# Filler matmuls that keep the tensor engine's clock up across the norm tails, the delta-net inversion and the merge

A Trainium2 kernel in raw Bass, reviewed for correctness before it was run.

## The reference

~~~python
import math
import jax, jax.numpy as jnp
from jax import lax
import numpy as np
D_MODEL = 1024
BATCH = 1
SEQ = 256
DEPTH = 2
GRID_W = 64
CTX_LEN = 256
EPS = 1e-6
N_MOD = 9
DN_HEADS = 4
DN_HEAD_DIM = 128
DN_WIDTH = DN_HEADS * DN_HEAD_DIM
CONV_WIDTH = 3
DN_CHUNK = 64
DIFF_HEADS = 4
DIFF_QK_DIM = 64
DIFF_V_DIM = 2 * DIFF_QK_DIM
DIFF_WIDTH = DIFF_HEADS * DIFF_V_DIM
Q_BLOCK = 128
ROPE_BASE = 10000.0
RET_HEADS = 8
RET_KEY_DIM = D_MODEL // RET_HEADS
RET_VALUE_DIM = 2 * RET_KEY_DIM
RET_V_WIDTH = RET_HEADS * RET_VALUE_DIM
RET_CHUNK = 64
D_FF = 2816
N_AB_LAYERS = (DEPTH + 1) // 2
N_RET_LAYERS = DEPTH // 2
AB_SIZES = [DN_WIDTH] * 4 + [2 * DN_HEADS] * 2 + [DIFF_WIDTH] * 3
AB_IN = sum(AB_SIZES)
RET_SIZES = [RET_HEADS * RET_KEY_DIM] * 2 + [RET_V_WIDTH] * 2
RET_IN = sum(RET_SIZES)
kernel_name = "hybrid_deltanet_diffattn_retention_macaron_dit"
F32 = jnp.float32
def rms_norm(x, w=None):
    xf = x.astype(F32)
    y = xf * lax.rsqrt(jnp.mean(xf * xf, axis=-1, keepdims=True) + EPS)
    if w is not None:
        y = y * w.astype(F32)
    return y.astype(x.dtype)
def l2norm(t):
    return t * lax.rsqrt(jnp.sum(t * t, axis=-1, keepdims=True) + EPS)
def split_cols(p, sizes):
    return jnp.split(p, [int(s) for s in np.cumsum(sizes)[:-1]], axis=-1)
def to_heads(t, n):
    B, L, _ = t.shape
    return t.reshape(B, L, n, -1).transpose(0, 2, 1, 3)
def ada_in(x, g, m, s):
    return rms_norm(x, g) * (1 + m[:, 3 * s + 1][:, None, :]) + m[:, 3 * s][:, None, :]
def ada_gate(m, s):
    return m[:, 3 * s + 2][:, None, :]
def swiglu(h, w_in, w_out):
    g, u = jnp.split(h @ w_in, 2, axis=-1)
    return (jax.nn.silu(g) * u) @ w_out
def rotate_half(x):
    x1, x2 = jnp.split(x, 2, axis=-1)
    return jnp.concatenate([-x2, x1], axis=-1)
def rope(x, ang):
    cos = jnp.concatenate([jnp.cos(ang)] * 2, axis=-1)
    sin = jnp.concatenate([jnp.sin(ang)] * 2, axis=-1)
    return x * cos + rotate_half(x) * sin
def axial_angles(L):
    rows = L // GRID_W
    r, cidx = jnp.meshgrid(jnp.arange(rows), jnp.arange(GRID_W), indexing='ij')
    axis_dim = DIFF_QK_DIM // 2
    inv = ROPE_BASE ** (-jnp.arange(0, axis_dim, 2, dtype=F32) / axis_dim)
    return (r.reshape(-1).astype(F32)[:, None] * inv, cidx.reshape(-1).astype(F32)[:, None] * inv)
def axial_rope(x, ang_r, ang_c):
    xr, xc = jnp.split(x, 2, axis=-1)
    return jnp.concatenate([rope(xr, ang_r), rope(xc, ang_c)], axis=-1)
def short_conv(u, w):
    k = w.shape[0]
    return lax.conv_general_dilated(u, w.astype(u.dtype)[:, None, :], window_strides=(1,),
                                    padding=[(k // 2, k // 2)],
                                    dimension_numbers=('NWC', 'WIO', 'NWC'),
                                    feature_group_count=u.shape[-1])
def two_pass(fn, ctx_seqs, lat_seqs, S0):
    outs_c, outs_l = [], []
    for d in range(2):
        f = (lambda t: jnp.flip(t, 2)) if d == 1 else (lambda t: t)
        oc, S = fn(d, [f(t) for t in ctx_seqs], S0)
        ol, _ = fn(d, [f(t) for t in lat_seqs], S)
        outs_c.append(f(oc))
        outs_l.append(f(ol))
    return outs_c[0] + outs_c[1], outs_l[0] + outs_l[1]
def gated_delta_chunked(q, k, v, log_a, beta, S0):
    B, H, L, _ = q.shape
    dv = v.shape[-1]
    C = DN_CHUNK
    n = L // C
    q, k, v = (t.reshape(B, H, n, C, t.shape[-1]) for t in (q, k, v))
    log_a, beta = (t.reshape(B, H, n, C) for t in (log_a, beta))
    g = jnp.cumsum(log_a, axis=-1)
    tril = jnp.tril(jnp.ones((C, C), bool))
    strict = jnp.tril(jnp.ones((C, C), bool), -1)
    gamma = jnp.exp(jnp.where(tril, g[..., :, None] - g[..., None, :], -jnp.inf))
    kb = k * beta[..., None]
    lower = jnp.where(strict, jnp.einsum('bhnid,bhnjd->bhnij', kb, k) * gamma, 0.0)
    tmat = lower + jnp.eye(C, dtype=lower.dtype)
    solve = lambda rhs: lax.linalg.triangular_solve(tmat, rhs, left_side=True, lower=True,
                                                    unit_diagonal=True)
    u = solve(v * beta[..., None])
    w = solve(kb * jnp.exp(g)[..., None])
    qk = jnp.einsum('bhnid,bhnjd->bhnij', q, k) * gamma
    def step(S, inp):
        q_i, k_i, u_i, w_i, g_i, qk_i = inp
        v_new = u_i - jnp.einsum('bhcd,bhde->bhce', w_i, S)
        o = (jnp.einsum('bhcd,bhde->bhce', q_i * jnp.exp(g_i)[..., None], S)
             + jnp.einsum('bhij,bhje->bhie', qk_i, v_new))
        g_last = g_i[..., -1:]
        S = (S * jnp.exp(g_last)[..., None]
             + jnp.einsum('bhcd,bhce->bhde', k_i * jnp.exp(g_last - g_i)[..., None], v_new))
        return S, o
    xs = tuple(jnp.moveaxis(t, 2, 0) for t in (q, k, u, w, g, qk))
    S, o = lax.scan(step, S0, xs)
    return jnp.moveaxis(o, 0, 2).reshape(B, H, L, dv), S
def retention_chunked(q, k, v, log_gamma, S0):
    B, H, L, _ = q.shape
    dv = v.shape[-1]
    C = RET_CHUNK
    n = L // C
    q, k, v = (t.reshape(B, H, n, C, t.shape[-1]) for t in (q, k, v))
    pos = jnp.arange(C, dtype=F32)
    lg = log_gamma[:, None]
    tril = jnp.tril(jnp.ones((C, C), bool))
    dec = jnp.exp(jnp.where(tril, (pos[:, None] - pos[None, :]) * lg[:, :, None], -jnp.inf))
    o_inner = jnp.einsum('bhnij,bhnje->bhnie',
                         jnp.einsum('bhnid,bhnjd->bhnij', q, k) * dec[:, None], v)
    q_dec = jnp.exp(lg * (pos + 1))[:, :, None]
    k_dec = jnp.exp(lg * (C - 1 - pos))[:, :, None]
    c_dec = jnp.exp(log_gamma * C)[:, None, None]
    def step(S, inp):
        q_i, k_i, v_i, o_i = inp
        o = o_i + jnp.einsum('bhcd,bhde->bhce', q_i, S) * q_dec
        S = S * c_dec + jnp.einsum('bhcd,bhce->bhde', k_i * k_dec, v_i)
        return S, o
    xs = tuple(jnp.moveaxis(t, 2, 0) for t in (q, k, v, o_inner))
    S, o = lax.scan(step, S0, xs)
    return jnp.moveaxis(o, 0, 2).reshape(B, H, L, dv), S
def diff_attend(q, k, v, lam_full):
    s = jnp.einsum('bhmqd,bhmkd->bhmqk', q, k) * DIFF_QK_DIM ** -0.5
    p = jax.nn.softmax(s, axis=-1)
    return jnp.einsum('bhqk,bhkd->bhqd', p[:, :, 0] - lam_full * p[:, :, 1], v)
def ab_mixer(hc, hl, w_in, conv_w, A_log, dt_bias, dn_norm_w, lam, subln_w, w_out,
             layer_idx, with_ctx_out):
    pc = split_cols(hc @ w_in, AB_SIZES)
    pl = split_cols(hl @ w_in, AB_SIZES)
    B, L, _ = hl.shape
    A_log = A_log.astype(F32)
    dt_bias = dt_bias.astype(F32)
    def dn_seqs(p):
        q, k, v, _, a, b = p[:6]
        qkv = jax.nn.silu(short_conv(jnp.concatenate([q, k, v], axis=-1), conv_w)).astype(F32)
        q, k, v = (to_heads(t, DN_HEADS) for t in jnp.split(qkv, 3, axis=-1))
        q = l2norm(q) * DN_HEAD_DIM ** -0.5
        k = l2norm(k)
        Bs, Ls, _ = a.shape
        a = a.astype(F32).reshape(Bs, Ls, 2, DN_HEADS)
        b = b.astype(F32).reshape(Bs, Ls, 2, DN_HEADS)
        log_a = (-jnp.exp(A_log) * jax.nn.softplus(a + dt_bias)).transpose(0, 3, 1, 2)
        beta = jax.nn.sigmoid(b).transpose(0, 3, 1, 2)
        return [q, k, v, log_a, beta]
    S0 = jnp.zeros((B, DN_HEADS, DN_HEAD_DIM, DN_HEAD_DIM), F32)
    dn_fn = lambda d, s, S: gated_delta_chunked(s[0], s[1], s[2], s[3][..., d], s[4][..., d], S)
    dn_c, dn_l = two_pass(dn_fn, dn_seqs(pc), dn_seqs(pl), S0)
    def dn_merge(o, z):
        Bs, H, Ls, dv = o.shape
        y = rms_norm(o.transpose(0, 2, 1, 3), dn_norm_w) * jax.nn.silu(z.astype(F32)).reshape(Bs, Ls, H, dv)
        return y.reshape(Bs, Ls, H * dv)
    lambda_init = 0.8 - 0.6 * math.exp(-0.3 * layer_idx)
    lamf = lam.astype(F32)
    lam_full = jnp.exp(jnp.sum(lamf[0] * lamf[1])) - jnp.exp(jnp.sum(lamf[2] * lamf[3])) + lambda_init
    def diff_qkv(p):
        q, k, v = p[6:]
        Bs, Ls, _ = q.shape
        q, k = (t.astype(F32).reshape(Bs, Ls, DIFF_HEADS, 2, DIFF_QK_DIM).transpose(0, 2, 3, 1, 4)
                for t in (q, k))
        return q, k, to_heads(v, DIFF_HEADS).astype(F32)
    def diff_merge(o):
        Bs, H, Ls, dv = o.shape
        return (rms_norm(o, subln_w) * (1 - lambda_init)).transpose(0, 2, 1, 3).reshape(Bs, Ls, H * dv)
    qc, kc, vc = diff_qkv(pc)
    ql, kl, vl = diff_qkv(pl)
    ang_r, ang_c = axial_angles(L)
    ql, kl = axial_rope(ql, ang_r, ang_c), axial_rope(kl, ang_r, ang_c)
    k_all = jnp.concatenate([kc, kl], axis=3)
    v_all = jnp.concatenate([vc, vl], axis=2)
    nb = L // Q_BLOCK
    qb = jnp.moveaxis(ql.reshape(B, DIFF_HEADS, 2, nb, Q_BLOCK, DIFF_QK_DIM), 3, 0)
    ol = lax.map(lambda qi: diff_attend(qi, k_all, v_all, lam_full), qb)
    ol = jnp.moveaxis(ol, 0, 2).reshape(B, DIFF_HEADS, L, DIFF_V_DIM)
    y_l = jnp.concatenate([dn_merge(dn_l, pl[3]), diff_merge(ol)], axis=-1).astype(hl.dtype) @ w_out
    if not with_ctx_out:
        return None, y_l
    oc = diff_attend(qc, kc, vc, lam_full)
    y_c = jnp.concatenate([dn_merge(dn_c, pc[3]), diff_merge(oc)], axis=-1).astype(hc.dtype) @ w_out
    return y_c, y_l
def ret_mixer(hc, hl, w_in, decay_logit, w_out, with_ctx_out):
    def stream(h, rotate):
        q, k, v, g = split_cols(h @ w_in, RET_SIZES)
        q, k, v = (to_heads(t, RET_HEADS).astype(F32) for t in (q, k, v))
        if rotate:
            inv = ROPE_BASE ** (-jnp.linspace(0.0, 1.0, RET_KEY_DIM // 2, dtype=F32))
            ang = jnp.arange(h.shape[1], dtype=F32)[:, None] * inv
            q, k = rope(q, ang), rope(k, ang)
        return [q, k * RET_KEY_DIM ** -0.5, v], g
    sc, gc = stream(hc, False)
    sl, gl = stream(hl, True)
    log_gamma = jax.nn.log_sigmoid(decay_logit.astype(F32))
    S0 = jnp.zeros((hl.shape[0], RET_HEADS, RET_KEY_DIM, RET_VALUE_DIM), F32)
    ret_fn = lambda d, s, S: retention_chunked(s[0], s[1], s[2], log_gamma[d], S)
    oc, ol = two_pass(ret_fn, sc, sl, S0)
    def merge(o, g, dtype):
        Bs, H, Ls, dv = o.shape
        y = rms_norm(o.transpose(0, 2, 1, 3)).reshape(Bs, Ls, H * dv) * jax.nn.silu(g.astype(F32))
        return y.astype(dtype) @ w_out
    y_l = merge(ol, gl, hl.dtype)
    if not with_ctx_out:
        return None, y_l
    return merge(oc, gc, hc.dtype), y_l
def setup_inputs(seed: int = 0) -> dict:
    key = jax.random.key(seed)
    ks = jax.random.split(key, 24)
    nrm = lambda k, shape, s: jax.random.normal(k, shape, F32) * s
    x = nrm(ks[0], (BATCH, SEQ, D_MODEL), 1.0)
    c = nrm(ks[1], (BATCH, D_MODEL), 1.0)
    ctx = nrm(ks[2], (BATCH, CTX_LEN, D_MODEL), 1.0)
    c_ctx = nrm(ks[3], (D_MODEL,), 1.0)
    ada_w = nrm(ks[4], (DEPTH, D_MODEL, N_MOD * D_MODEL), D_MODEL ** -0.5)
    ada_b = nrm(ks[5], (DEPTH, N_MOD * D_MODEL), 0.01)
    norm_w = 1.0 + nrm(ks[6], (DEPTH, 3, D_MODEL), 0.02)
    final_norm_w = 1.0 + nrm(ks[7], (D_MODEL,), 0.02)
    ffn_w_in = nrm(ks[8], (DEPTH, 2, D_MODEL, 2 * D_FF), D_MODEL ** -0.5)
    ffn_w_out = nrm(ks[9], (DEPTH, 2, D_FF, D_MODEL), D_FF ** -0.5)
    ab_w_in = nrm(ks[10], (N_AB_LAYERS, D_MODEL, AB_IN), D_MODEL ** -0.5)
    ab_conv_w = nrm(ks[11], (N_AB_LAYERS, CONV_WIDTH, 3 * DN_WIDTH), CONV_WIDTH ** -0.5)
    dn_A_log = jnp.log(jax.random.uniform(ks[12], (N_AB_LAYERS, 2, DN_HEADS), F32, 1.0, 16.0))
    dt = jnp.exp(jax.random.uniform(ks[13], (N_AB_LAYERS, 2, DN_HEADS), F32,
                                    math.log(1e-3), math.log(1e-1)))
    dn_dt_bias = dt + jnp.log(-jnp.expm1(-dt))
    dn_norm_w = 1.0 + nrm(ks[14], (N_AB_LAYERS, DN_HEAD_DIM), 0.02)
    diff_lambda = nrm(ks[15], (N_AB_LAYERS, 4, DIFF_QK_DIM), 0.1)
    diff_subln_w = 1.0 + nrm(ks[16], (N_AB_LAYERS, DIFF_V_DIM), 0.02)
    ab_w_out = nrm(ks[17], (N_AB_LAYERS, DN_WIDTH + DIFF_WIDTH, D_MODEL), (DN_WIDTH + DIFF_WIDTH) ** -0.5)
    ret_w_in = nrm(ks[18], (N_RET_LAYERS, D_MODEL, RET_IN), D_MODEL ** -0.5)
    base_logit = jnp.asarray(np.log(2.0 ** (5.0 + np.arange(RET_HEADS)) - 1.0).astype(np.float32))
    ret_decay_logit = base_logit + nrm(ks[19], (N_RET_LAYERS, 2, RET_HEADS), 0.1)
    ret_w_out = nrm(ks[20], (N_RET_LAYERS, RET_V_WIDTH, D_MODEL), RET_V_WIDTH ** -0.5)
    return {"x": x, "c": c, "ctx": ctx, "c_ctx": c_ctx, "ada_w": ada_w, "ada_b": ada_b,
            "norm_w": norm_w, "final_norm_w": final_norm_w, "ffn_w_in": ffn_w_in,
            "ffn_w_out": ffn_w_out, "ab_w_in": ab_w_in, "ab_conv_w": ab_conv_w,
            "dn_A_log": dn_A_log, "dn_dt_bias": dn_dt_bias, "dn_norm_w": dn_norm_w,
            "diff_lambda": diff_lambda, "diff_subln_w": diff_subln_w, "ab_w_out": ab_w_out,
            "ret_w_in": ret_w_in, "ret_decay_logit": ret_decay_logit, "ret_w_out": ret_w_out}
def reference(x, c, ctx, c_ctx, ada_w, ada_b, norm_w, final_norm_w, ffn_w_in, ffn_w_out,
              ab_w_in, ab_conv_w, dn_A_log, dn_dt_bias, dn_norm_w, diff_lambda, diff_subln_w,
              ab_w_out, ret_w_in, ret_decay_logit, ret_w_out):
    xc = ctx
    s_lat = jax.nn.silu(c)
    s_ctx = jax.nn.silu(c_ctx)[None]
    for l in range(DEPTH):
        last = l == DEPTH - 1
        m_lat = (s_lat @ ada_w[l] + ada_b[l]).reshape(-1, N_MOD, D_MODEL)
        m_ctx = (s_ctx @ ada_w[l] + ada_b[l]).reshape(1, N_MOD, D_MODEL)
        x = x + 0.5 * ada_gate(m_lat, 0) * swiglu(ada_in(x, norm_w[l, 0], m_lat, 0), ffn_w_in[l, 0], ffn_w_out[l, 0])
        xc = xc + 0.5 * ada_gate(m_ctx, 0) * swiglu(ada_in(xc, norm_w[l, 0], m_ctx, 0), ffn_w_in[l, 0], ffn_w_out[l, 0])
        hl = ada_in(x, norm_w[l, 1], m_lat, 1)
        hc = ada_in(xc, norm_w[l, 1], m_ctx, 1)
        i = l // 2
        if l % 2 == 0:
            yc, yl = ab_mixer(hc, hl, ab_w_in[i], ab_conv_w[i], dn_A_log[i], dn_dt_bias[i],
                              dn_norm_w[i], diff_lambda[i], diff_subln_w[i], ab_w_out[i],
                              l, not last)
        else:
            yc, yl = ret_mixer(hc, hl, ret_w_in[i], ret_decay_logit[i], ret_w_out[i], not last)
        x = x + ada_gate(m_lat, 1) * yl
        x = x + 0.5 * ada_gate(m_lat, 2) * swiglu(ada_in(x, norm_w[l, 2], m_lat, 2), ffn_w_in[l, 1], ffn_w_out[l, 1])
        if not last:
            xc = xc + ada_gate(m_ctx, 1) * yc
            xc = xc + 0.5 * ada_gate(m_ctx, 2) * swiglu(ada_in(xc, norm_w[l, 2], m_ctx, 2), ffn_w_in[l, 1], ffn_w_out[l, 1])
    return rms_norm(x, final_norm_w)
_drawn_inputs = setup_inputs
def setup_inputs(seed=0):
    import zlib
    import numpy as np
    out = dict(_drawn_inputs(seed))
    spreads = {}
    factors = {}
    for name, (base, spread) in spreads.items():
        noise = np.random.default_rng([zlib.crc32(name.encode()), seed]).standard_normal(out[name].shape)
        drawn = base * np.exp(spread * noise) if base else spread * noise
        out[name] = __import__('jax').numpy.asarray(drawn.astype(out[name].dtype))
    for name, factor in factors.items():
        out[name] = (out[name] * factor).astype(out[name].dtype)
    return out
~~~

## The kernel before

This version passed the check below.

Parts that the change does not touch are left out, as marked.

~~~python
import math
import numpy as np
import concourse.bass as bass
from concourse import mybir
F32 = mybir.dt.float32
F32R = mybir.dt.float32r
BF16 = mybir.dt.bfloat16
ALU = mybir.AluOpType
ACT = mybir.ActivationFunctionType
AX = mybir.AxisListType
P = 128
D = 1024
KD = D // P
SEQ = 256
T = 2 * SEQ
NT = T // P
FF = 2816
NF = FF // P
FA, FB = 12, 10
DNH, DFH, RH = 4, 4, 8
EPS = 1e-6
LAMBDA_INIT = 0.8 - 0.6 * math.exp(0.0)
NADA = 2 * 9 * KD
CTX, LAT = slice(0, SEQ), slice(SEQ, T)
NEG = -1.0e30
LEVELS = 7
C_ID, C_ONE, C_TRIF, C_TRIB, C_CUTF, C_CUTB, C_ROTD, C_ROTR = range(8)
C_COSD, C_SIND = 8 * P, 8 * P + SEQ
NCONST = 8 * P + 2 * SEQ
def constants():
# ... lines 31 to 50 left out
    for p in range(P):
        q = p % 64
        ang[p] = (row if q < 32 else col) * inv[q % 16]
    const = np.concatenate([np.asarray(b, f32) for b in blocks] + [np.cos(ang), np.sin(ang)], axis=1)
    levels = np.zeros((LEVELS, P, P), f32)
    for s in range(LEVELS):
# ... lines 57 to 66 left out
    ret = np.concatenate(ret + [np.cos(angr), np.sin(angr)], axis=1).astype(f32)
    return const.astype(f32), levels, ret
class Tally:
    def __init__(self, sem):
# ... lines 71 to 86 left out
def build(nc, a):
    sems = {}
    def sem(name):
        if name not in sems:
            sems[name] = nc.alloc_semaphore(name)
# ... lines 92 to 117 left out
    prod, at_prod = put("prod", [P, 2, T])
    const, _ = put("const", [P, NCONST])
    mcol, _ = put("mcol", [P, 2, NADA])
    mbias, _ = put("mbias", [P, NADA])
# ... lines 122 to 132 left out
    KB = 1024
# ... lines 134 to 153 left out
        eg[c], _ = put(f"grown{c}", [P, 2, DNH, P], at=at_ring + (0, 16)[c] * KB + 4 * KB)
        q_eg[c], _ = put(f"q_grown{c}", [P, 2, DNH, P], at=(at_sil, at_prod)[c])
    for d in range(2):
        state[d], _ = put(f"state{d}", [P, DNH, P], at=at_ring - 16 * KB + (4 + 2 * d) * KB)
        v_new[d], _ = put(f"v_new{d}", [P, DNH, P], at=at_ring - 8 * KB + (4 + 2 * d) * KB)
        resid[d], _ = put(f"resid{d}", [P, DNH, P], at=at_ring + 8 * KB + (4 + 2 * d) * KB)
    levels, _ = put("levels", [P, LEVELS * P], at=at_r + 64 * KB)
    g_sums, _ = put("g_sums", [P, 3, 32], at=at_r + 68 * KB)
    g_rest, _ = put("g_rest", [P, 2, 32], at=at_r + 68 * KB + 512)
    g_exps, _ = put("g_exps", [P, 2, 32], at=at_r + 69 * KB)
    dn_o, _ = put("dn_o", [P, NT, DNH, P], at=at_r + 16 * KB)
    y_dn, _ = put("y_dn", [P, DNH, T], at=at_r)
    o_sq, _ = put("o_sq", [P, NT * DNH, P], at=at_r + 8 * KB)
    df_sq, _ = put("df_sq", [P, NT * DFH, P], at=at_r)
    y_df, _ = put("y_df", [P, DFH, T], at=at_h + 24 * KB)
    rq, _ = put("rq", [P, RH, SEQ], at=at_r)
    rk, _ = put("rk", [P, RH, T], at=at_r + 8 * KB)
    rv, _ = put("rv", [P, NT, 2 * D], at=at_r + 24 * KB)
    rg, _ = put("rg", [P, 16, SEQ], at=at_r + 56 * KB)
    ry_hi, _ = put("ry_hi", [P, 16, SEQ], F32R, at=at_r + 56 * KB)
    ry_lo, _ = put("ry_lo", [P, 16, SEQ], F32R, at=at_r + 8 * KB)
    rc, _ = put("rc", [P, 12 * SEQ], at=at_ada)
    r_decay = [put(f"r_decay{i}", [P, 4 * SEQ], at=at_h + 4 * KB * i)[0] for i in range(2)]
    r_back = [put(f"r_back{i}", [P, 4 * SEQ], at=at_h + (8 + 4 * i) * KB)[0] for i in range(2)]
    r_probs = [put(f"r_probs{i}", [P, 4 * SEQ], at=at_h + (16 + 4 * i) * KB)[0] for i in range(2)]
    r_kst = [put(f"r_kst{i}", [P, T], at=at_h + (24 + 2 * i) * KB)[0] for i in range(2)]
    r_square, _ = put("r_square", [P, 2 * SEQ], at=at_h + 28 * KB)
    ps = nc.alloc_psum_tensor("ps", [P, 8, 512], F32)
    NRM = 4
    def c_(i):
        return const[:, i * P:(i + 1) * P]
    ident, ones = c_(C_ID), c_(C_ONE)
    def over(ap, n):
        return ap.unsqueeze(1).to_broadcast([P, n, ap.shape[1]])
    def spread(ap, n):
        return ap.unsqueeze(2).to_broadcast([P, ap.shape[1], n])
    runs = []
    def run(name, n, elems, source):
        s0 = sum(r[2] for r in runs)
        runs.append((name, s0, n, elems, source))
    def ffn_runs(j):
        def up(f0):
            return lambda r: a["w_up"][j, bass.ds(f0 + r, 1)].rearrange("a p n -> (a p) n")
        def down(f0, nf):
            return lambda r: a["w_down"][j, bass.ds(r, 1), :, f0 * P:(f0 + nf) * P].rearrange("a p n -> (a p) n")
        run(f"up{j}a", FA, 2048, up(0))
        run(f"down{j}a", KD, FA * P, down(0, FA))
        run(f"up{j}b", FB, 2048, up(FA))
        run(f"down{j}b", KD, FB * P, down(FA, FB))
    def tiles(key, t0):
        return lambda r: a[key][bass.ds(t0 + r, 1)].rearrange("a p n -> (a p) n")
    ffn_runs(0)
    run("diff", 6, 2048, tiles("w_ab", 0))
    run("ab", 1, D, lambda r: a["w_ab16"])
    run("conv", 6, 2048, tiles("w_ab", 6))
    run("z", 2, 2048, tiles("w_ab", 12))
    run("about", KD, D, tiles("w_ab_out", 0))
    ffn_runs(1)
    ffn_runs(2)
    run("retq", 4, 2048, tiles("w_ret", 0))
    run("retk", 4, 2048, tiles("w_ret", 4))
    run("retv", 8, 2048, tiles("w_ret", 8))
    run("retg", 8, 2048, tiles("w_ret", 16))
    run("retout", KD, 2048, tiles("w_ret_out", 0))
    ffn_runs(3)
    R = {r[0]: r for r in runs}
    STEPS = sum(r[2] for r in runs)
    ELEMS = [r[3] for r in runs for _ in range(r[2])]
# ... lines 222 to 263 left out
    c_silu = sem("c_silu")
    norms = ["n00", "n01", "n02", "n10", "n11", "n12", "fin"]
    chunks_before = {n: KD * i for i, n in enumerate(norms)}
    ups_before = {}
# ... lines 268 to 272 left out
    RESIDENT = 9
    ADA_SHIFT = KD
    ADA_START = 2 * KD
    c_loaded, x_loaded = sem("c_loaded"), sem("x_loaded")
    ada0_ready, ada0_done = [sem(f"ada0_ready{k}") for k in range(KD)], sem("ada0_done")
    def sp_program(sp):
# ... lines 279 to 281 left out
        sp.dma_start(x[:], a["xT"]).then_inc(x_loaded, 16)
        sp.dma_start(const[:], a["const"]).then_inc(x_loaded, 16)
        for k in range(KD):
            sp.dma_start(ada0[:, k, :], a["ada0"][k]).then_inc(ada0_ready[k], 16)
# ... lines 286 to 292 left out
        for name, s0, n, elems, source in runs:
            def load(s, slot, r, wait=True):
                if wait:
                    sp.wait_ge(lo_ready, s - 1)
# ... lines 297 to 316 left out
    ADA_BEFORE_DN = ADA_START + 60 + 2
    def pool_program(pool):
        def tile(t, slot, wait=True):
            if wait:
                pool.wait_ge(ada_dot, 2 * t - 2)
# ... lines 322 to 374 left out
    def act_down_norm(act, name, norm, cols):
# ... lines 376 to 383 left out
        walk(act, name, body, skip=2)
    def act_root(act, norm, t0, scale):
        k = norms.index(norm)
        act.wait_ge(ssq_done, sums_before(norm) + (KD if norm == "n00" else 1))
        act.activation(norm_columns(norm, t0, 0), ps[:, NRM, t0:NT], ACT.Sqrt, bias=vecs[:, 2:3],
                       scale=scale).then_inc(root_done, 1)
    def act_modulate(act, norm):
# ... lines 391 to 410 left out
    def live(norm):
        return ((1, LAT),) if norm in ("n12", "fin") else ((0, CTX), (1, LAT))
    ALL = slice(0, T)
    def scalar_program(act):
# ... lines 415 to 454 left out
        act_up(act, "up3b", LAT)
        act_down_norm(act, "down3b", "fin", LAT)
        act_root(act, "fin", 2, 1.0 / D)
    order_v = Tally(sem("vector_order"))
    def split_lo(dve, s, slot, elems):
# ... lines 460 to 471 left out
    def dve_up(dve, name, cols, ada):
        u0, t0 = ups_before[name], ada_next[0]
        n = cols.stop - cols.start
        def body(s, slot, r, ahead):
# ... lines 476 to 486 left out
            for q in range(ada):
                ada_tile(dve, t0 + ada * r + q, (t0 + q) % 2)
        walk(dve, name, body, skip=2)
        ada_next[0] += ada * R[name][2]
    def dve_down(dve, name, norm_gate, streams, ada, norm=None):
        k, t0 = norms.index(norm_gate), ada_next[0]
        total = streams[-1][1].stop - streams[0][1].start
        def body(s, slot, r, ahead):
# ... lines 495 to 508 left out
            if ada and not (ada == 2 and isinstance(r, int) and r == KD - 1):
                ada_tile(dve, t0 + r, (t0 + slot + R[name][1]) % 2)
        walk(dve, name, body, skip=2 if norm else 0)
        ada_next[0] += R[name][2] if ada else 0
# ... lines 513 to 526 left out
    def dve_gate(dve, norm):
# ... lines 528 to 533 left out
        order_v.wait_by(dve)
    def norm_columns(norm, t0, at):
        first = 320 + 16 * norms.index(norm) + at
        return small[:, first + t0:first + NT]
    def dve_inverse(dve, norm, t0):
        dve.wait_ge(root_done, norms.index(norm) + 1)
        dve.reciprocal(norm_columns(norm, t0, 8), norm_columns(norm, t0, 0)).then_inc(inverse_done, 1)
    def dve_modulate(dve, norm):
        base_c, cols = chunks_before[norm], streams_of(norm)
# ... lines 543 to 563 left out
    BOTH = ((0, CTX), (1, LAT))
    ONLY = ((1, LAT),)
    def vector_program(dve):
# ... lines 567 to 627 left out
        dve_up(dve, "up3b", LAT, 0)
        dve_down(dve, "down3b", "n12", ONLY, 0, norm="fin")
        dve_inverse(dve, "fin", 2)
        dve.wait_ge(rstd_done, len(norms))
        for c in range(KD):
            last = dve.scalar_tensor_tensor(out=x[:, c, LAT], in0=x[:, c, LAT], scalar=norm_g[:, 6, c:c + 1],
                                            in1=ps[:, NRM, LAT], op0=ALU.mult, op1=ALU.mult)
            if c % (KD // 2) == KD // 2 - 1:
                last.then_inc(sem("out_ready"), 1)
    def products(pe, out, slot, off, nk, rhs_hi, rhs_lo, first=True, last=True):
        for k in range(nk):
            hi = w_hi[slot][:, off + k * P:off + (k + 1) * P]
            lo = w_lo[slot][:, off + k * P:off + (k + 1) * P]
            pe.matmul(out, lo, rhs_hi(k), start=first and k == 0, stop=False)
            pe.matmul(out, hi, rhs_lo(k), start=False, stop=False)
            mm = pe.matmul(out, hi, rhs_hi(k), start=False, stop=last and k == nk - 1)
        return mm
    def pe_ready(pe, s):
        pe.wait_ge(lo_ready, s + 1)
        pe.wait_ge(acc_free, s + 1)
    def pair_products(pe, s, slot, cols, norm=None):
        pe_ready(pe, s)
        for k in range(KD if norm else 0):
            pe.wait_ge(h_lo_done, chunks_before[norm] + k + 1)
            for u in range(2):
                mm = products(pe, ps[:, 2 * slot + u, cols], slot, u * D + k * P, 1, lambda _: h_hi[:, k, cols],
                              lambda _: h_lo[:, k, cols], k == 0, k == KD - 1)
        for u in range(0 if norm else 2):
            mm = products(pe, ps[:, 2 * slot + u, cols], slot, u * D, KD,
                          lambda k: h_hi[:, k, cols], lambda k: h_lo[:, k, cols])
        mm.then_inc(step_done, 1)
    def pe_pairs(pe, name, cols, norm=None):
        def body(s, slot, r, ahead):
            pair_products(pe, s, slot, cols, norm if isinstance(r, int) and r == 0 else None)
        walk(pe, name, body, skip=2)
    def pe_ssq(pe, norm, r, squares, t0):
        for t in range(t0, NT):
            mm = pe.matmul(ps[:, NRM, t:t + 1], squares[:, (t - t0) * P:(t - t0 + 1) * P], ones[:, 0:1],
                           start=r == 0 and t == t0, stop=r == KD - 1, skip_group_check=True)
        return mm
    def pe_down(pe, name, nk, hi, lo, cols, norm=None, up=None, t0=0, ready=None):
        s0 = R[name][1]
        def body(s, slot, r, ahead):
            pe_ready(pe, s)
            if up and isinstance(r, int) and r == 0:
                pe.wait_ge(hidden_lo, up - 1)
            for k in range(nk):
                if up and isinstance(r, int) and r == 0 and k == nk - 1:
                    pe.wait_ge(hidden_lo, up)
                if ready and isinstance(r, int) and r == 0:
                    ready(k)
                whi = w_hi[slot][:, k * P:(k + 1) * P]
                wlo = w_lo[slot][:, k * P:(k + 1) * P]
                pe.matmul(ps[:, 2 * slot, cols], wlo, hi(k), start=k == 0, stop=False)
                pe.matmul(ps[:, 2 * slot, cols], whi, lo(k), start=False, stop=False)
                mm = pe.matmul(ps[:, 2 * slot, cols], whi, hi(k), start=False, stop=k == nk - 1)
            mm.then_inc(step_done, 1)
        walk(pe, name, body, skip=2)
        if norm:
            pe.wait_ge(sq_added, adds_before(norm) + KD - 2)
            pe_ssq(pe, norm, 0, sil[:, 0], t0)
            pe.wait_ge(sq_ready, chunks_before[norm] + KD)
            pe_ssq(pe, norm, KD - 1, prod[:, (s0 + KD - 1) % 2], t0).then_inc(ssq_done, 1)
    def pe_rstd(pe, norm, t0):
        pe.wait_ge(inverse_done, norms.index(norm) + 1)
        inverse = norm_columns(norm, 0, 8)
        for t in range(t0, NT):
            mm = pe.matmul(ps[:, NRM, t * P:(t + 1) * P], inverse[:, t:t + 1].to_broadcast([P, P]), ident,
                           start=True, stop=True)
        mm.then_inc(rstd_done, 1)
    def pe_ffn(pe, j, cols, of, norm, t0):
        for part, nf in (("a", FA), ("b", FB)):
            name = f"up{j}{part}"
            pe_pairs(pe, name, cols, norm=of if part == "a" else None)
            pe_down(pe, f"down{j}{part}", nf, lambda k: hid_hi[:, k, cols], lambda k: hid_lo[:, k, cols], cols,
                    norm=norm if part == "b" else None, up=ups_before[name] + nf, t0=t0)
    def tensor_program(pe):
        pe.wait_ge(x_loaded, 32)
        for r in range(KD):
            pe.wait_ge(sq_ready, r + 1)
            pe_ssq(pe, "n00", r, prod[:, r % 2], 0).then_inc(ssq_done, 1)
        pe.wait_ge(c_silu, 1)
        for k in range(KD):
            pe.wait_ge(ada0_ready[k], 16)
            for n in range(KD):
                mm = pe.matmul(ps[:, 5, 2 * n:2 * n + 2], ada0[:, k, n * P:(n + 1) * P],
                               c_cols[:, 2 * k:2 * k + 2], start=k == 0 and n == 0, stop=k == KD - 1,
                               skip_group_check=True)
        mm.then_inc(ada0_done, 1)
        pe_rstd(pe, "n00", 0)
        pe_ffn(pe, 0, ALL, "n00", "n01", 0)
        pe_rstd(pe, "n01", 0)
        pe_ab(pe)
        def about_ready(k):
            if k == DFH:
                pe_merge(pe)
            pe.wait_ge(y_lo_done, k + 1)
        pe_down(pe, "about", KD, lambda k: h_hi[:, k, :], lambda k: h_lo[:, k, :], ALL, norm="n02",
                ready=about_ready)
        pe_rstd(pe, "n02", 0)
        pe_ffn(pe, 1, ALL, "n02", "n10", 0)
        pe_rstd(pe, "n10", 0)
        pe_ffn(pe, 2, ALL, "n10", "n11", 0)
        pe_rstd(pe, "n11", 0)
        pe_ret(pe)
        pe_down(pe, "retout", 16, lambda k: ry_hi[:, k, :], lambda k: ry_lo[:, k, :], LAT, norm="n12", t0=2,
                ready=lambda k: pe.wait_ge(r_lo, k // 2 + 1))
        pe_rstd(pe, "n12", 2)
        pe_ffn(pe, 3, LAT, "n12", "fin", 2)
        pe_rstd(pe, "fin", 2)
    dnf = dn[:].rearrange("p a h t -> p (a h) t")
    S_AB = R["ab"][1]
    S_Z_END = R["about"][1]
    ab_turned, ab_placed = sem("ab_turned"), sem("ab_placed")
    gates, _ = put("gates", [P, 12, 32])
    ab_tok, G_Y, G_ABS, G_EXP, G_S, G_S2, G_POLY, G_OUT = (gates[:, n, :] for n in range(8))
    log_decay, beta, g_tmp = gates[:, 8, :], gates[:, 9, :], gates[:, 10, :]
    ab_raw, _ = put("ab_raw", [P, NT, 16])
    qk_inv = small[:, 460:492].rearrange("p (w t h) -> p w t h", w=2, t=NT)
    qk_root = small[:, 16:48].rearrange("p (w t h) -> p w t h", w=2, t=NT)
    attn_s, _ = put("attn_s", [P, 6])
    attn_n, _ = put("attn_n", [P, 2, 12])
    at_probs = [put(f"at_probs{i}", [P, 2, T], at=at_r + 4 * KB * i)[0] for i in range(2)]
    at_mixed = [put(f"at_mixed{i}", [P, T], at=at_r + (8 + 2 * i) * KB)[0] for i in range(2)]
    at_turned = [put(f"at_turned{i}", [P, T], at=at_r + (12 + 2 * i) * KB)[0] for i in range(2)]
    abs_ready, exp_ready = sem("abs_ready"), sem("exp_ready")
    def dve_softplus(dve, y, out, n, use):
        ab, ex, s, s2, p = (g[:, 0:n] for g in (G_ABS, G_EXP, G_S, G_S2, G_POLY))
        order_v.inc(dve.tensor_scalar(ab, y, -1.0, None, ALU.mult))
# ... lines 757 to 787 left out
    ATTN = [(h, qt, SEQ if qt < 2 else T) for h in range(DFH) for qt in range(NT)]
    S_DIFF_END = R["conv"][1]
    DV_BANKS = (4, 5, 6, 4)
    def pe_diff(pe):
# ... lines 792 to 800 left out
        for n in range(len(ATTN) + 2):
            if n < len(ATTN):
# ... lines 803 to 805 left out
                for m in range(2):
                    rows = slice(64 * m, 64 * m + 64)
                    mm = pe.matmul(ps[:, 2 * (n % 2) + m, 0:nk], df[rows, h, qt * P:(qt + 1) * P],
                                   df[rows, 4 + h, 0:nk], start=True, stop=True)
                mm.then_inc(scores_done, 1)
            if n >= 2:
# ... lines 812 to 818 left out
    def pe_rotate_diff(pe, j):
        pe.wait_ge(acc_free, R["diff"][1] + j + 3)
        if j >= 2:
            pe.wait_ge(rope_done, j - 1)
        pe.matmul(ps[:, 5 + j % 2, :], c_(C_ROTD), df[:, 2 * j:2 * j + 2, LAT], start=True, stop=True) \
          .then_inc(rot_done, 1)
    def pe_turn_probs(pe, n):
# ... lines 826 to 869 left out
    def dve_rope_diff(dve, j):
# ... lines 871 to 875 left out
        rot = ps[:, 5 + j % 2, :].rearrange("p (a t) -> p a t", a=2)
        dve.tensor_tensor(p2, rot, over(const[:, C_SIND:C_SIND + SEQ], 2), ALU.mult)
        order_v.inc(dve.tensor_tensor(lat, lat, over(const[:, C_COSD:C_COSD + SEQ], 2), ALU.mult))
        order_v.wait_by(dve)
        dve.tensor_tensor(lat, lat, p2, ALU.add).then_inc(rope_done, 1)
# ... lines 881 to 1045 left out
    def pe_qk_sums(pe):
        pe.wait_ge(qk_squared, 1)
        for w in range(2):
            for t in range(NT):
                for h in range(DNH):
                    col = 16 * w + 4 * t + h
                    mm = pe.matmul(ps[:, NRM, col:col + 1], dn_sq[:, w, h, t * P:(t + 1) * P], ones[:, 0:1],
                                   start=col == 0, stop=True, skip_group_check=True)
        mm.then_inc(qk_summed, 1)
    def pe_turn_kv(pe):
# ... lines 1056 to 1097 left out
    INV_PE = stages(["G", "KK", "QK", "X0"] + [f"{n}{l}" for l in range(1, LEVELS - 1) for n in "XCT"]
                    + [f"X{LEVELS - 1}", f"T{LEVELS - 1}"])
    INV_ACT = stages(["DEC", "EG", "FILL"] + [f"{n}{l}" for l in range(1, LEVELS) for n in "QX"])
    INV_DVE = stages(["ARG", "SYS", "M0", "N0", "T0", "N1", "T1", "GRAM", "N2", "T2", "QE",
                      "N3", "T3", "KE", "N4", "T4", "N5", "T5", "T6", "KD"])
    INV_POOL = stages([f"M{l}" for l in range(1, LEVELS)])
    iv_pool = [sem(f"dn_masked{c}") for c in range(2)]
    RUNS = [(s, b) for s in range(2) for b in range(2)]
# ... lines 1106 to 1109 left out
    ST_PE = stages([f"{n}{s}{b}" for s, b in RUNS for n in ("KS", "V", "O", "S")
                    if not (n == "KS" and first(s, b)) and not (n == "S" and last(s, b))])
    ST_DVE = stages([f"{n}{s}{b}" for s, b in RUNS for n in ("R", "VN", "OUT", "ST")
# ... lines 1113 to 1117 left out
    CUTS, TRIS = (C_CUTF, C_CUTB), (C_TRIF, C_TRIB)
# ... lines 1119 to 1131 left out
    def parted(ap, l):
        if l == 0:
            return ap.rearrange("p (h m s) -> p h m s", h=DNH, s=2)
        return ap.rearrange("p (m s r) -> p m s r", s=2, r=1 << l)
    ident_parted = bass.AP(const[:].tensor, C_ID * P, [list(const[:].ap[0]), [0, DNH], [2, P // 2], [1, 2]])
    ident_other = bass.AP(const[:].tensor, C_ID * P + 1, [list(const[:].ap[0]), [0, DNH], [2, P // 2], [-1, 2]])
    def bank(n, d):
        return ps[:, 4 * d + n, :]
    def bank4(n, d):
        return bank(n, d).rearrange("p (h d) -> p h d", h=4)
    def both(ap):
        return ap.unsqueeze(1).to_broadcast([P, 2, DNH, P])
# ... lines 1144 to 1157 left out
    def pe_deltanet(pe):
        pe.wait_ge(df_placed, NT)
        pe.wait_ge(gates_ready, 1)
        for n, m in enumerate((C_TRIF, C_TRIB, C_ONE)):
            mm = pe.matmul(ps[:, 7, n * 32:(n + 1) * 32], c_(m), log_decay, start=True, stop=True)
        mm.then_inc(g_summed, 1)
        pe.wait_ge(qk_inverse, 1)
        pe.wait_ge(k_feat_done, NT)
        pe.wait_ge(k_tok_done, NT)
        pe.wait_ge(v_tok_done, NT)
        for s in range(2):
            pe_invert(pe, s)
            for b in range(2):
                pe_scan(pe, s, b)
    def pe_invert(pe, s):
        for c in range(2):
            tt = 2 * s + c
            if s == 1:
                for d in range(2):
                    scan(pe, st_dve, ST_DVE, d, "OUT01")
                    scan(pe, st_dve, ST_DVE, d, "ST01")
            for d in range(2):
                for h in range(DNH):
                    col = tt * 8 + 4 * d + h
                    mm = pe.matmul(bank(d, c)[:, h * P:(h + 1) * P], log_decay[:, col:col + 1].to_broadcast([P, P]),
                                   c_(TRIS[d]), start=True, stop=True)
            mm.then_inc(iv_pe[c], 1)
            k = [dn[:, 1, h, tt * P:(tt + 1) * P] for h in range(DNH)]
            for h in range(DNH):
                mm = pe.matmul(bank(2, c)[:, h * P:(h + 1) * P], k[h], k[h], start=True, stop=True)
            mm.then_inc(iv_pe[c], 1)
            if c == 1 and s == 0:
                pe.wait_ge(g_read, 1)
            for h in range(DNH):
                mm = pe.matmul(bank(3, c)[:, h * P:(h + 1) * P], k[h], dn[:, 0, h, tt * P:(tt + 1) * P],
                               start=True, stop=True)
            mm.then_inc(iv_pe[c], 1)
        for c in range(2):
            inv(pe, iv_act, INV_ACT, c, s, "EG")
            inv(pe, iv_dve, INV_DVE, c, s, "M0")
            for h in range(DNH):
                mm = pe.transpose(bank(0, c)[:, h * P:(h + 1) * P], cut[c][:, h, :], ident)
            mm.then_inc(iv_pe[c], 1)
        for l in range(1, LEVELS):
            for c in range(2):
                inv(pe, iv_act, INV_ACT, c, s, "FILL")
                inv(pe, iv_dve, INV_DVE, c, s, f"N{l - 1}")
                inv(pe, iv_pool, INV_POOL, c, s, f"M{l}")
                for h in range(DNH):
                    mm = pe.matmul(bank(0, c)[:, h * P:(h + 1) * P], cut[c][:, h, :], crossed(nrm[c], l, h),
                                   start=True, stop=True)
                mm.then_inc(iv_pe[c], 1)
            for c in range(2):
                inv(pe, iv_act, INV_ACT, c, s, f"X{l}")
                if l < LEVELS - 1:
                    for h in range(DNH):
                        mm = pe.matmul(bank(1, c)[:, h * P:(h + 1) * P], turned[c][:, h, :], xb[c][:, h, :],
                                       start=True, stop=True)
                    mm.then_inc(iv_pe[c], 1)
                for h in range(DNH):
                    mm = pe.matmul(bank(2, c)[:, h * P:(h + 1) * P], xb[c][:, h, :], turned[c][:, h, :],
                                   start=True, stop=True)
                mm.then_inc(iv_pe[c], 1)
    def pe_scan(pe, s, b):
        step = f"{s}{b}"
        before = f"{(2 * s + b - 1) // 2}{(b + 1) % 2}"
        if b == 0:
            for c in range(2):
                inv(pe, iv_dve, INV_DVE, c, s, "T6")
        if not first(s, b):
            for d in range(2):
                c = chunk(d, s, b) % 2
                scan(pe, st_dve, ST_DVE, d, "ST" + before)
                inv(pe, iv_dve, INV_DVE, c, s, "KE")
                for h in range(DNH):
                    mm = pe.matmul(bank(0, d)[:, h * P:(h + 1) * P], eg[c][:, d, h, :], state[d][:, h, :],
                                   start=True, stop=True)
                mm.then_inc(st_pe[d], 1)
            for d in range(2):
# ... lines 1237 to 1241 left out
                for h in range(DNH):
                    pe.matmul(bank(2, d)[:, h * P:(h + 1) * P], q_eg[c][:, d, h, :], state[d][:, h, :],
                              start=h == 0, stop=False, skip_group_check=True)
        for d in range(2):
            tt = chunk(d, s, b)
            if not first(s, b):
                scan(pe, st_dve, ST_DVE, d, "R" + step)
            for h in range(DNH):
                r = v_tok[:, tt, h, :] if first(s, b) else resid[d][:, h, :]
                mm = pe.matmul(bank(1, d)[:, h * P:(h + 1) * P], trn[tt % 2][:, 1 - d, h, :], r, start=True, stop=True)
            mm.then_inc(st_pe[d], 1)
        for d in range(2):
            c = chunk(d, s, b) % 2
            scan(pe, st_dve, ST_DVE, d, "VN" + step)
            for h in range(DNH):
                mm = pe.matmul(bank(2, d)[:, h * P:(h + 1) * P], decay[c][:, d, h, :], v_new[d][:, h, :],
                               start=first(s, b), stop=True, skip_group_check=True)
            mm.then_inc(st_pe[d], 1)
            if not last(s, b):
                inv(pe, iv_dve, INV_DVE, c, s, "KD")
                for h in range(DNH):
                    mm = pe.matmul(bank(3, d)[:, h * P:(h + 1) * P], k_decay[c][:, d, h, :], v_new[d][:, h, :],
                                   start=True, stop=True)
                mm.then_inc(st_pe[d], 1)
    ST_ACT = stages(["OUT00", "OUT10"])
    def act_deltanet(act):
        act.wait_ge(g_ready, 1)
        act.activation(g_exps[:], g_rest[:], ACT.Exp).then_inc(g_grown, 1)
        for s in range(2):
# ... lines 1271 to 1279 left out
            for c in range(2):
                act.activation(crossed(nrm[c], 0, other=True), ident_other, ACT.Copy)
                act.activation(crossed(trn[c], 0, other=True), ident_other, ACT.Copy).then_inc(iv_act[c], 1)
            for l in range(1, LEVELS):
                for c in range(2):
# ... lines 1285 to 1288 left out
                for c in range(2):
                    inv(act, iv_pe, INV_PE, c, s, f"X{l}")
                    act.activation(heads(xb[c]), bank(0, c), ACT.Copy).then_inc(iv_act[c], 1)
            for d in range(2):
                scan(act, st_pe, ST_PE, d, f"O{s}0")
                act.activation(dn_o[:, chunk(d, s, 0)].rearrange("p h d -> p (h d)"), bank(2, d), ACT.Copy) \
                   .then_inc(st_act[d], 1)
    def dve_deltanet(dve):
# ... lines 1297 to 1310 left out
    def dve_invert(dve, s):
# ... lines 1312 to 1335 left out
        for c in range(2):
            inv(dve, iv_pe, INV_PE, c, s, "X0")
            dve.tensor_tensor(crossed(nrm[c], 0), ident_parted, parted(bank(0, c), 0), ALU.subtract).then_inc(iv_dve[c], 1)
            inv(dve, iv_dve, INV_DVE, c, s, "M0")
            dve.tensor_tensor(crossed(trn[c], 0), ident_parted, parted(heads(cut[c]), 0), ALU.subtract) \
               .then_inc(iv_dve[c], 1)
        for l in range(1, LEVELS - 1):
            for c in range(2):
# ... lines 1344 to 1350 left out
                part = crossed(nrm[c], l)
                dve.tensor_tensor(part, part, parted(bank(1, c), l), ALU.subtract).then_inc(iv_dve[c], 1)
                inv(dve, iv_pe, INV_PE, c, s, f"T{l}")
                part = crossed(trn[c], l)
                dve.tensor_tensor(part, part, parted(bank(2, c), l), ALU.subtract).then_inc(iv_dve[c], 1)
                if l == 1:
                    inv(dve, iv_pe, INV_PE, c, s, "QK")
                    dve.tensor_tensor(decay[c][:].rearrange("p d h n -> p d (h n)"),
                                      decay[c][:].rearrange("p d h n -> p d (h n)"),
                                      bank(3, c).unsqueeze(1).to_broadcast([P, 2, DNH * P]), ALU.mult) \
                       .then_inc(iv_dve[c], 1)
                if l == 2:
# ... lines 1363 to 1369 left out
        for c in range(2):
            inv(dve, iv_pe, INV_PE, c, s, "T6")
            part = crossed(trn[c], LEVELS - 1)
            dve.tensor_tensor(part, part, parted(bank(2, c), LEVELS - 1), ALU.subtract).then_inc(iv_dve[c], 1)
        dve.wait_ge(g_grown, 1)
        for c in range(2):
# ... lines 1376 to 1432 left out
        deltanet_done(dve)
        def split(c):
            dve.wait_ge(y_hi_done, c + 1)
            dve.tensor_tensor(h_lo[:, c, :], y_chunk(c), h_hi[:, c, :].bitcast(F32), ALU.subtract).then_inc(y_lo_done, 1)
        order_v.inc(dve.tensor_tensor(o_stat[2], q_scale, q_scale, ALU.mult))
        for half in range(2):
            hh = slice(8 * half, 8 * half + 8)
            dve.wait_ge(o_squared, half + 1)
            order_v.inc(dve.tensor_reduce(o_stat[0][:, hh], o_sq[:, hh], AX.X, ALU.add))
            order_v.wait_by(dve)
            dve.tensor_tensor(o_stat[0][:, hh], o_stat[0][:, hh], o_stat[2][:, hh], ALU.mult).then_inc(o_summed, 1)
            split(half)
        dve.wait_ge(o_rooted, 1)
        order_v.inc(dve.reciprocal(o_stat[2], o_stat[1]))
        order_v.wait_by(dve)
        order_v.inc(dve.tensor_tensor(o_stat[2], o_stat[2], q_scale, ALU.mult))
        order_v.wait_by(dve)
        for half in range(2):
            hh = slice(8 * half, 8 * half + 8)
            dve.tensor_tensor(o_heads[:, hh], o_heads[:, hh], spread(o_stat[2][:, hh], P), ALU.mult).then_inc(o_scaled, 1)
        split(2)
        split(3)
        for t in range(NT):
            dve.wait_ge(o_turned, t + 1)
            dve.scalar_tensor_tensor(out=y_dn[:, :, t * P:(t + 1) * P],
                                     in0=ps[:, 4 + t, :].rearrange("p (h d) -> p h d", h=4),
                                     scalar=vecs[:, 0:1], in1=dn[:, 3, :, t * P:(t + 1) * P],
                                     op0=ALU.mult, op1=ALU.mult).then_inc(o_gated, 1)
        dve.wait_ge(o_gated, NT)
        for c in range(DFH, KD):
            split(c)
    def pe_merge(pe):
        for t in range(NT):
            pe.wait_ge(o_scaled, t // 2 + 1)
            for h in range(DNH):
                mm = pe.transpose(ps[:, 4 + t, h * P:(h + 1) * P], dn_o[:, t, h, :], ident)
            mm.then_inc(o_turned, 1)
    def pe_ab(pe):
        def diff_body(s, slot, r):
            pair_products(pe, s, slot, ALL, "n01" if r == 0 else None)
            if r >= 4:
                pe_rotate_diff(pe, 2 * r - 8)
                pe_rotate_diff(pe, 2 * r - 7)
        for r in range(R["diff"][2]):
            diff_body(R["diff"][1] + r, (R["diff"][1] + r) % 2, r)
        pe_ab16(pe)
        pe_diff(pe)
        pe_pairs(pe, "conv", ALL)
        def z_body(s, slot, r, ahead):
            pair_products(pe, s, slot, ALL)
            if r == 0:
                pe_qk_sums(pe)
        walk(pe, "z", z_body)
        pe_turn_df(pe)
        pe_turn_kv(pe)
        pe_deltanet(pe)
    def act_ab(act):
        act_plain(act, "diff")
        act_plain(act, "ab")
        act_diff(act)
        act_gate_exps(act)
        act_df_norm(act)
        act_conv(act)
        act_turn_kv(act)
        act_deltanet(act)
# ... lines 1498 to 1528 left out
    LEAD, LAG = 1, 2
    def head_slots(eng, body):
# ... lines 1531 to 1534 left out
        with eng.Fori(0, (RH - LEAD - LAG) // 2) as i:
            for b in range(2):
                body(2 * i + LAG + b, b, lambda g: True)
        for h in range(LAG + (RH - LEAD - LAG) // 2 * 2, RH + LAG):
            straight(h)
    sil2 = [sil[:, i, :].rearrange("p (a t) -> p a t", a=2) for i in range(2)]
    prod2 = [prod[:, i, :].rearrange("p (a t) -> p a t", a=2) for i in range(2)]
    S_RG = R["retg"][1]
    COS_R, SIN_R = rc[:, 10 * SEQ:11 * SEQ], rc[:, 11 * SEQ:12 * SEQ]
# ... lines 1544 to 1553 left out
    def pe_rotate(pe, s, slot, r):
        pe.wait_ge(acc_free, s + 3)
        pe.matmul(ps[:, 5 + slot, :], c_(C_ROTR), sil[:, slot, :], start=True, stop=True).then_inc(rrot, 1)
    def pe_ret(pe):
        def lagged(name, cols, follow):
# ... lines 1559 to 1581 left out
        def body(h, b, has):
            if has(1):
# ... lines 1584 to 1586 left out
                for kt in range(NT):
                    mm = pe.matmul(ps[:, 2 * (1 - b) + kt // 2, (kt % 2) * 256:(kt % 2 + 1) * 256],
                                   r_kst[1 - b][:, kt * P:(kt + 1) * P],
                                   rq[:, bass.ds(h + 1, 1), :].rearrange("p a t -> p (a t)"), start=True, stop=True)
                mm.then_inc(r_scores, 1)
            if has(0):
# ... lines 1593 to 1763 left out
def lay_out(x, c, ctx, c_ctx, ada_w, ada_b, norm_w, final_norm_w, ffn_w_in, ffn_w_out, ab_w_in, ab_conv_w,
# ... lines 1765 to 1769 left out
    def pairs(w, n):
        return columns(w, n).reshape(n // 2, 2, P, -1).transpose(0, 2, 1, 3).reshape(n // 2, P, -1)
    const, levels, ret = constants()
    tokens = np.concatenate([ctx[0], x[0]], axis=0)
    w = ab_w_in[0]
    return {
# ... lines 1776 to 1791 left out
        "a_log": np.tile(dn_A_log.reshape(1, 8), (1, NT)), "dt_bias": np.tile(dn_dt_bias.reshape(1, 8), (1, NT)),
        "ret_decay": ret_decay_logit.reshape(1, 16), "lam": diff_lambda.reshape(1, 256),
        "const": const, "levels": levels, "ret_tables": ret,
    }
def kernel(**inputs):
# ... lines 1797 to 1801 left out
    for name, v in arrays.items():
        aps[name] = nc.dram_tensor(f"in_{name}", v.shape, mybir.dt.from_np(v.dtype), kind="ExternalInput").ap()
    aps["out"] = nc.dram_tensor("out_y", (P, KD, SEQ), F32, kind="ExternalOutput").ap()
# ... lines 1805 to 1809 left out
~~~

## The change

The tensor engine idles while the other engines finish a norm, the first stages of the chunk inversion or the attention merge, and idling lets its clock fall back. The change adds `keep_warm`, which issues a counted run of bf16 matmuls on a view of the identity and ones constants, into a PSUM bank that holds nothing live at that point. Runs are placed around the sum-of-squares and rstd steps, after the `pe_ab` section, around `pe_merge`, and between the `EG` and `M0` waits of `pe_invert`. No result of these matmuls is ever read, and no semaphore is added or moved.

~~~diff
--- before.py
+++ after.py
@@ -182,8 +182,9 @@
     NRM = 4
     def c_(i):
         return const[:, i * P:(i + 1) * P]
     ident, ones = c_(C_ID), c_(C_ONE)
+    idle_tile = const[:, 0:256].bitcast(BF16)
     def over(ap, n):
         return ap.unsqueeze(1).to_broadcast([P, n, ap.shape[1]])
     def spread(ap, n):
         return ap.unsqueeze(2).to_broadcast([P, ap.shape[1], n])
@@ -659,8 +660,11 @@
     def pe_pairs(pe, name, cols, norm=None):
         def body(s, slot, r, ahead):
             pair_products(pe, s, slot, cols, norm if isinstance(r, int) and r == 0 else None)
         walk(pe, name, body, skip=2)
+    def keep_warm(pe, n, bank):
+        for _ in range(n):
+            pe.matmul(ps[:, bank, :], idle_tile[:, 0:P], idle_tile[:, 0:512], start=True, stop=True)
     def pe_ssq(pe, norm, r, squares, t0):
         for t in range(t0, NT):
             mm = pe.matmul(ps[:, NRM, t:t + 1], squares[:, (t - t0) * P:(t - t0 + 1) * P], ones[:, 0:1],
                            start=r == 0 and t == t0, stop=r == KD - 1, skip_group_check=True)
@@ -683,19 +687,24 @@
                 mm = pe.matmul(ps[:, 2 * slot, cols], whi, hi(k), start=False, stop=k == nk - 1)
             mm.then_inc(step_done, 1)
         walk(pe, name, body, skip=2)
         if norm:
+            keep_warm(pe, 2, 6)
             pe.wait_ge(sq_added, adds_before(norm) + KD - 2)
             pe_ssq(pe, norm, 0, sil[:, 0], t0)
+            keep_warm(pe, 3, 6)
             pe.wait_ge(sq_ready, chunks_before[norm] + KD)
             pe_ssq(pe, norm, KD - 1, prod[:, (s0 + KD - 1) % 2], t0).then_inc(ssq_done, 1)
+            keep_warm(pe, 6, 6)
     def pe_rstd(pe, norm, t0):
         pe.wait_ge(inverse_done, norms.index(norm) + 1)
         inverse = norm_columns(norm, 0, 8)
         for t in range(t0, NT):
             mm = pe.matmul(ps[:, NRM, t * P:(t + 1) * P], inverse[:, t:t + 1].to_broadcast([P, P]), ident,
                            start=True, stop=True)
         mm.then_inc(rstd_done, 1)
+        if norm != "fin":
+            keep_warm(pe, 14 if t0 == 0 else 9, 6)
     def pe_ffn(pe, j, cols, of, norm, t0):
         for part, nf in (("a", FA), ("b", FB)):
             name = f"up{j}{part}"
             pe_pairs(pe, name, cols, norm=of if part == "a" else None)
@@ -717,11 +726,13 @@
         pe_rstd(pe, "n00", 0)
         pe_ffn(pe, 0, ALL, "n00", "n01", 0)
         pe_rstd(pe, "n01", 0)
         pe_ab(pe)
+        keep_warm(pe, 15, 1)
         def about_ready(k):
             if k == DFH:
                 pe_merge(pe)
+                keep_warm(pe, 10, 1)
             pe.wait_ge(y_lo_done, k + 1)
         pe_down(pe, "about", KD, lambda k: h_hi[:, k, :], lambda k: h_lo[:, k, :], ALL, norm="n02",
                 ready=about_ready)
         pe_rstd(pe, "n02", 0)
@@ -1193,8 +1204,9 @@
                                start=True, stop=True)
             mm.then_inc(iv_pe[c], 1)
         for c in range(2):
             inv(pe, iv_act, INV_ACT, c, s, "EG")
+            keep_warm(pe, 10, 4 * c)
             inv(pe, iv_dve, INV_DVE, c, s, "M0")
             for h in range(DNH):
                 mm = pe.transpose(bank(0, c)[:, h * P:(h + 1) * P], cut[c][:, h, :], ident)
             mm.then_inc(iv_pe[c], 1)
@@ -1461,8 +1473,9 @@
         dve.wait_ge(o_gated, NT)
         for c in range(DFH, KD):
             split(c)
     def pe_merge(pe):
+        keep_warm(pe, 7, 1)
         for t in range(NT):
             pe.wait_ge(o_scaled, t // 2 + 1)
             for h in range(DNH):
                 mm = pe.transpose(ps[:, 4 + t, h * P:(h + 1) * P], dn_o[:, t, h, :], ident)
~~~

## The check

The check is the build for the chip, then a run in the instruction-level simulator with its race detector on. The run must end, and the outputs must be finite and agree with the reference within bounds. The ways it can end:

A. it passes
B. a data race: two accesses to the same memory (SBUF, PSUM or DRAM) that nothing orders, a PSUM bank conflict among them
C. a semaphore race: a wait that different increments can meet, or an increment or clear that is not ordered with a wait and can change what the wait sees
D. deadlock or hang: instructions wait on each other for ever, whether the build finds the cycle, the simulator stops, or the run times out
E. NaN or inf turns up in an output or on the way
F. wrong values: finite, but they differ from the reference by more than the check allows
G. a read of memory that was never written or still holds another tile's data, or an access out of bounds
H. the build refuses the kernel: no space, an operand or instruction that the hardware rules do not allow, or a check of the builder such as low-precision accumulation
I. the chip stops the program with an error

## The review, before the run

The fillers add no wait and no increment, so every semaphore count is unchanged. A new cycle or a wait met by the wrong increment has no source. What remains is PSUM ownership, operand legality and accumulation state.

**Bank `4 * c` in `pe_invert` (least trusted).** `bank(n, d)` is `ps[:, 4 * d + n, :]`, so the filler overwrites `bank(0, c)`, bank 0 or 4. That bank has just held the d = 0 half of the G product.
- Its readers are ACT's `EG` and DVE's `ARG`. Before the change, the next PE write came after both `EG` and `M0`; now it comes after `EG` alone.
- `INV_ACT` lists `"DEC", "EG", "FILL"` on one semaphore per c, so `EG` follows `DEC`. `DEC` is the exponential of what `ARG` leaves in `decay[c]`, so it should wait for `ARG`. Then `ARG` → `DEC` → `EG` → PE covers the DVE read too.
- `SYS` needs the key Gram product, which is in `bank(2, c)`, and `M0` is its masked form. Neither needs bank 0. The bodies are left out, so this rests on the stage names.
- The X0 transposes then rewrite all 512 columns.

**Bank 6 in `pe_down` and `pe_rstd`.** The step accumulators use `2 * slot`, banks 0 and 2, and the norm uses `NRM = 4`.
- For n00 and n01 no visible code has used bank 6 before. `pe_rotate_diff` writes it later, on the same engine.
- For n02, `pe_merge` put t = 2 into bank 6 and DVE reads it through `ps[:, 4 + t, :]`. The first step of `about` waits `y_lo_done` up to 8. DVE reaches increments 5 to 8 only after `dve.wait_ge(o_gated, NT)`, so the read is finished.
- For n10 and n11, the visible tensor program puts only fillers there.
- For n12, retention used bank 6 for rotation and perhaps head work. The first `retout` step waits `r_lo` for `k // 2 + 1`, reaching 8, so every head's low part exists. The reads that fed it precede that.
- For `fin`, nothing has touched the bank since.

**Bank 1 around `about`.** It is `bank(1, 0)`. Its last product is V of the final scan step, read by `VN11`, and PE waits for `"VN" + step` before the O matmuls. OUT reads bank 2 or 6. `about` accumulates in bank 0 or 2, so no reader shares bank 1 with the three filler runs.

**Accumulation bits.** The Trainium skill's PSUM page says a first matmul clears the written bits of its whole bank. The open groups during fillers are the ssq group in bank 4 and the `about` step in `2 * slot`. The fillers there go to bank 6 and bank 1. The bank-4 filler in `pe_invert` falls where no group is open. No group is cut in two.

**Operands.** `const[:, 0:256]` is 256 fp32 columns, hence 512 bf16 ones, matching `idle_tile[:, 0:512]` and the 512-column bank. Every 1.0 splits into bf16 0 and 1, so values are finite and sums stay at or below 128. PE waits `x_loaded` at 32 first, which needs both DMAs. The output is fp32. The doubt is whether `bitcast` rescales the last dimension on a size change; visible uses are between 4-byte types.

**Same-engine overwrites.** Repeated `start=True` writes to one bank come from PE alone. The same skill page says matmuls land in issue order, and accumulating matmuls already rewrite addresses without waits.

**Later readers.** Fillers after `rstd_done` or `ssq_done` carry no increment. Another engine next reads those banks only after a later PE product with its own increment.

**Numerics.** No live value changes.

A 80%, B 9%, C 1%, D 1%, E 1%, F 2%, G 1%, H 4%, I 1%.

Forecast: A.

## The result

The version passed the check. It also gave the right result on a Trainium2 chip.

## An earlier try

An earlier version of this change failed with a data race:

~~~text
PsumBankConflict: PSUM bank conflict (core 0): DVE READ(ps) and the earlier PE WRITE(ps) both use PSUM bank 5, partitions 0-31, and nothing orders them: the earlier instruction is PE instruction #110 and engine DVE is only synchronized with PE instructions through #96. Two engines may not access one 2048-byte PSUM bank within the same 32-partition quadrant at the same time, reads included and whether or not their bytes overlap (here partitions 0-127 on PE and 0-127 on DVE): the bank is one single-ported RAM per partition and the hardware does not arbitrate. On trn2 the NEFF runs to completion and NRT reports TRAINIUM_NC_ERROR_TYPE_PSUM_COLLISION (NRT_EXEC_COMPLETED_WITH_ERR, code 1004), a colliding read can return corrupted data and a colliding Activation or DVE write is mostly dropped; measured for every pairing of a PE write, an Activation read or write and a DVE read or write in one block, clean across quadrants and across banks. Order the two with a semaphore wait, or put them on different banks. (neuron-cc's scheduler fences such pairs, in a pass concourse does not run; Tile serializes the accesses to each PSUM bank.)
[cut]
~~~

From that version to this one:

~~~diff
--- before.py
+++ after.py
@@ -682,34 +682,34 @@
                     ready(k)
                 whi = w_hi[slot][:, k * P:(k + 1) * P]
                 wlo = w_lo[slot][:, k * P:(k + 1) * P]
                 pe.matmul(ps[:, 2 * slot, cols], wlo, hi(k), start=k == 0, stop=False)
                 pe.matmul(ps[:, 2 * slot, cols], whi, lo(k), start=False, stop=False)
                 mm = pe.matmul(ps[:, 2 * slot, cols], whi, hi(k), start=False, stop=k == nk - 1)
             mm.then_inc(step_done, 1)
         walk(pe, name, body, skip=2)
         if norm:
-            keep_warm(pe, 2, 5)
+            keep_warm(pe, 2, 6)
             pe.wait_ge(sq_added, adds_before(norm) + KD - 2)
             pe_ssq(pe, norm, 0, sil[:, 0], t0)
-            keep_warm(pe, 3, 5)
+            keep_warm(pe, 3, 6)
             pe.wait_ge(sq_ready, chunks_before[norm] + KD)
             pe_ssq(pe, norm, KD - 1, prod[:, (s0 + KD - 1) % 2], t0).then_inc(ssq_done, 1)
-            keep_warm(pe, 6, 5)
+            keep_warm(pe, 6, 6)
     def pe_rstd(pe, norm, t0):
         pe.wait_ge(inverse_done, norms.index(norm) + 1)
         inverse = norm_columns(norm, 0, 8)
         for t in range(t0, NT):
             mm = pe.matmul(ps[:, NRM, t * P:(t + 1) * P], inverse[:, t:t + 1].to_broadcast([P, P]), ident,
                            start=True, stop=True)
         mm.then_inc(rstd_done, 1)
         if norm != "fin":
-            keep_warm(pe, 14 if t0 == 0 else 9, 5)
+            keep_warm(pe, 14 if t0 == 0 else 9, 6)
     def pe_ffn(pe, j, cols, of, norm, t0):
         for part, nf in (("a", FA), ("b", FB)):
             name = f"up{j}{part}"
             pe_pairs(pe, name, cols, norm=of if part == "a" else None)
             pe_down(pe, f"down{j}{part}", nf, lambda k: hid_hi[:, k, cols], lambda k: hid_lo[:, k, cols], cols,
                     norm=norm if part == "b" else None, up=ups_before[name] + nf, t0=t0)
     def tensor_program(pe):
         pe.wait_ge(x_loaded, 32)
         for r in range(KD):
~~~

## Which parts matter

Each of these was run through the same check:

- the change without its part at lines 687 to 698 (from `pe.wait_ge(sq_added, adds_before(norm) + KD - 2)`) of the kernel before: passed the check

## Why

**What decides.** The earlier try differs from this version only in four `keep_warm` calls, which named bank 5 and now name bank 6. That version raced and this one passes, so the bank alone made the difference.

**Bank 5, the earlier fault.** The tool names a DVE read and a PE write on bank 5, with PE instruction #110 beyond the last one DVE is synchronized with, #96.
- Before `pe_rstd` for n00 the tensor program issues 8 × 4 = 32 sum-of-squares matmuls and 8 × 8 = 64 ada matmuls, 96 in all. The 96th carries `mm.then_inc(ada0_done, 1)`.
- `pe_rstd` for n00 then issues 97 to 100, and its 14 fillers would be 101 to 114. If waits are not numbered, #110 is one of those fillers.
- The ada product lies in bank 5 (`ps[:, 5, 2 * n:2 * n + 2]`). `ada0_done` tells readers that it is ready. Nothing visible makes PE wait for the read to end; `pe_rstd` waits only for `inverse_done`.
- The DVE line that reads bank 5 is left out, so that this is the ada read is inferred.

**Bank 6 now.**
- At n00 and n01 no visible code other than the fillers has used it before.
- At n02, `pe_merge` has put t = 2 there, and DVE reads it through `ps[:, 4 + t, :]`. PE's first `about` step waits `pe.wait_ge(y_lo_done, k + 1)` up to 8. DVE gives increments 5 to 8 after `dve.wait_ge(o_gated, NT)`, so the read has ended.
- Between n02 and n11 the visible PE code puts only fillers there.
- At n12 the order runs through `ready=lambda k: pe.wait_ge(r_lo, k // 2 + 1)`, which reaches 8. The retention reads of bank 6 are left out, so only the pass shows that they end first.

**Bank 1 at the merge.** Its last product is V of the final scan step. PE waits `scan(pe, st_dve, ST_DVE, d, "VN" + step)` before the O matmuls, so the DVE read is behind PE before `keep_warm(pe, 15, 1)`. The later fillers sit inside an open `about` group, but that group accumulates in `2 * slot`, bank 0 or 2.

**Bank `4 * c` in `pe_invert`.** The filler overwrites `bank(0, c)`, which held part of the G product, after the `EG` wait and before `M0`. The visible stage lists fit an order of ARG, then DEC, then EG, but the bodies are left out. The run without the part at lines 687 to 698 also passed; it kept these fillers and those on bank 1, so neither set leans on the norm fillers.

**Accumulation.** The sum-of-squares group stays open in bank 4 across `keep_warm(pe, 3, 6)`. The Trainium skill's PSUM page says that a first matmul clears the written bits of its whole bank in the quadrants it writes. The same filler on `NRM` would overwrite the partial sums and, since it writes all 512 columns, leave their bits set again. The closing `pe_ssq` would then add to the filler's products instead of to the sums, and the values would be wrong (not run).

**Operands and counts.** `const[:, 0:256]` gives 512 bf16 columns, each 0 or 1, and PE has waited `x_loaded` at 32. The passing build closes the question of the resizing `bitcast`. No filler carries an increment.

**Not settled.** No run isolates the merge or the inversion fillers, and none measures whether the clock stays up.

## On a chip

The chip gave the right result too, so correctness there rests on that run. Whether the fillers earn their time is left open: no timing is shown, and the Trainium skill's TensorE page says that the activity window runs freely, so the warm-up shifts from run to run.

## The review in hindsight

The forecast was right. The step that decided it was to audit bank 6 norm by norm instead of declaring it free once: "DVE reaches increments 5 to 8 only after `dve.wait_ge(o_gated, NT)`, so the read is finished." That is the question the earlier try answered wrongly for bank 5: whether PE is behind the last reader of the bank, not only whether the data has been produced.

The check on open groups was also sound, since it set the fillers' banks against the groups in bank 4 and in `2 * slot`.

The review put the least trust in the `pe_invert` filler and said openly that the order there rested on stage names. The pass bears the order out, though the lines that would prove it are not printed. The n12 sentence, "The reads that fed it precede that.", is stated more firmly than the printed code allows. The doubt over the resizing `bitcast` was fairly priced and came to nothing.

## What to carry to other kernels

A matmul whose result nobody reads still writes a PSUM bank. For each place that issues one, find the last access to that bank by another engine and a wait on PE that follows that access; a semaphore that says the product is ready does not do it. Check too that the bank's next user on another engine waits, itself or through another engine, for an increment on a PE matmul or transpose issued after the fillers, or on or behind a PE drain issued after them, since the fillers carry none. Check each call of a shared helper separately, since the early call after the ada product is the one that the race report's count points to. Keep such matmuls out of any bank with an open accumulation group, because a first matmul clears the written bits of the whole bank in the quadrants it writes.
